# A change to a kernel

A Trainium2 kernel in Tile. Each change is traced through the code before it is run; then its result is given, and at the end why.

## The inputs

From the reference program:

~~~python
D_MODEL = 1024
BATCH = 1
SEQ = 2048
DEPTH = 1
DEC_BATCH = 8
DEC_SEQ = 1
PAST_LEN = 16384
PAGE_SIZE = 128
A_WIDTH = D_MODEL
A_GROUPS = 8
A_GROUP_DIM = A_WIDTH // A_GROUPS
A_CHUNK = 128
B_HEADS = 8
B_HEAD_DIM = D_MODEL // B_HEADS
B_KEY = B_HEADS * B_HEAD_DIM
B_VAL = B_HEADS * B_HEAD_DIM
CONV_W = 4
CONV_DIM = 2 * B_KEY + B_VAL
B_CHUNK = 64
IN_SIZES = (A_WIDTH, A_WIDTH, A_WIDTH, CONV_DIM, B_VAL, B_HEADS, B_HEADS, D_MODEL, D_MODEL)
IN_DIM = 3 * A_WIDTH + CONV_DIM + B_VAL + 2 * B_HEADS + 2 * D_MODEL
EPS = 1e-6
kernel_name = "hybrid_gmlp_gated_deltanet_decode_step"
_first_inputs = setup_inputs
_narrow_inputs = setup_inputs
~~~

The reference program's inputs, by name, type and shape:

~~~text
x_prompt: float32 [1, 2048, 1024]
x_sample: float32 [8, 1, 1024]
state_gdn: float32 [1, 8, 8, 128, 128]
state_conv: float32 [1, 8, 3, 3072]
pre_norm: float32 [1, 1024]
w_in: float32 [1, 1024, 9232]
gmlp_norm: float32 [1, 1024]
w_spatial: float32 [1, 8, 128, 128]
b_spatial: float32 [1, 8, 128]
conv_w: float32 [1, 4, 3072]
a_log: float32 [1, 8]
dt_bias: float32 [1, 8]
gdn_norm: float32 [1, 128]
w_proj_a: float32 [1, 1024, 1024]
w_proj_b: float32 [1, 1024, 1024]
w_out: float32 [1, 1024, 1024]
post_norm: float32 [1, 1024]
~~~

## The kernel

This version passes the check below. Parts that the changes do not touch are left out, as marked.

~~~python
from collections import deque
from contextlib import ExitStack
import concourse.bass as bass
from concourse import mybir
F32 = mybir.dt.float32
F32R = mybir.dt.float32r
I32 = mybir.dt.int32
AF = mybir.ActivationFunctionType
ALU = mybir.AluOpType
AX = mybir.AxisListType
PSUM = bass.MemoryType.PSUM
DRAM = bass.MemoryType.DRAM
P = 128
KB = 8
NH = 8
NS = 8
EPS = 1e-6
HALF = 1024
WT = [1024, 1032]
TB3 = [(0, 344), (344, 344), (688, 336)]
TBS = [[(0, 512), (512, 512)], [(0, 344), (344, 344), (688, 344)]]
STRIDE = 2850
PIN = True
def hybrid_step(tc, d):
    nc = tc.nc
    if PIN:
        mm = lambda *a, **k: tc.keep_in_program_order(nc.tensor.matmul(*a, **k))
        transpose = lambda *a, **k: tc.keep_in_program_order(nc.tensor.transpose(*a, **k))
    else:
        mm, transpose = nc.tensor.matmul, nc.tensor.transpose
    top = ExitStack()
    cp = top.enter_context(tc.tile_pool(name="cp", bufs=1))
    ap = top.enter_context(tc.tile_pool(name="apool", bufs=1))
    wp = top.enter_context(tc.tile_pool(name="wp", bufs=2))
    tp = top.enter_context(tc.tile_pool(name="tp", bufs=3))
    dp = top.enter_context(tc.tile_pool(name="dp", bufs=1, space=DRAM))
    pa = top.enter_context(tc.tile_pool(name="pa", bufs=3, space=PSUM))
    dma = nc.sync.dma_start
    def big():
        return tp.tile([P, 3, 344], F32, tag="big", name="big", bufs=4)
    flat = lambda t: t.rearrange("p a b -> p (a b)")
    cst = cp.tile([P, 4 * P + 48], F32, name="cst")
    dma(cst, d["cst"])
    ident = cst[:, 0:P]
    uinc = cst[:, P:2 * P]
    ustr = cst[:, 2 * P:3 * P]
    ones = uinc[:, P - 1:P].to_broadcast([P, P])
    maskadd = cst[:, 3 * P:4 * P]
    fold = cst[0:32, 4 * P:4 * P + 16]
    idc = cst[:, 4 * P + 16:4 * P + 48]
    vecs = cp.tile([P, 17], F32, name="vecs")
    dma(vecs, d["vecs"])
    preg = vecs[:, 0:8]
    gmlpg = vecs[:, 8:16]
    gdng = vecs[:, 16:17]
    hb = cp.tile([P, 32], F32, name="hb")
    dma(hb, d["hvec"].partition_broadcast(P))
    dtb = hb[:, 8:16]
    ws00 = hb[:, 16:24]
    bs0 = hb[:, 24:32]
    convw = cp.tile([P, 24, 4], F32, name="convw")
    dma(convw, d["convw"])
    nea = cp.tile([P, 8], F32, name="nea")
    S = cp.tile([P, NH, P], F32, name="S")
    nc.gpsimd.memset(S, 0.0)
    hist = cp.tile([P, 24, 3], F32, name="hist")
    nc.gpsimd.memset(hist, 0.0)
    rx = cp.tile([P, 17], F32, name="rx")
    ssx = cp.tile([P, 17], F32, name="ssx")
    nc.gpsimd.memset(ssx[:, 16:17], 1.0)
    qs = cp.tile([P, 24, NS], F32, name="qs")
    zbs = cp.tile([P, NH, NS], F32, name="zbs")
    abs_d = dp.tile([NS, 16], F32, name="abs_d")
    nwt = cp.tile([P, 64], F32, name="nwt")
    m_sp = [[dp.tile([P, WT[f]], F32, name=f"m{f}_{g}") for g in range(8)] for f in range(2)]
    ya_sp = [dp.tile([8, P, WT[f]], F32, name=f"ya{f}") for f in range(2)]
    yb_sp = [dp.tile([8, P, WT[f]], F32, name=f"yb{f}") for f in range(2)]
    g_sp = [[[dp.tile([P, WT[f]], F32, name=f"g{f}_{s}_{j}") for j in range(8)] for s in range(2)] for f in range(2)]
    t1_sp = [[dp.tile([P, WT[f]], F32, name=f"t1{f}_{j}") for j in range(8)] for f in range(2)]
    mg_sp = [dp.tile([8, P, WT[f]], F32, name=f"mg{f}") for f in range(2)]
    gc_sp = [dp.tile([64, P], F32, name=f"gc{f}") for f in range(2)]
    def rsqrt(y, x, n, pp=P):
        t = nwt[:pp, :n]
        nc.vector.tensor_scalar(t.bitcast(I32), x.bitcast(I32), 1, None, ALU.logical_shift_right)
        nc.vector.tensor_scalar(y.bitcast(I32), t.bitcast(I32), -1, 0x5F3759DF, ALU.mult, ALU.add)
        for _ in range(3):
            nc.vector.tensor_tensor(t, y, y, ALU.mult)
            nc.vector.scalar_tensor_tensor(t, t, -0.5, x, ALU.mult, ALU.mult)
            nc.vector.scalar_tensor_tensor(y, t, 1.5, y, ALU.add, ALU.mult)
    bgq, chq, smq, cvq = deque(), deque(), deque(), deque()
    ended = set()
    def advance(q):
        while q:
            try:
                next(q[0])
                return True
            except StopIteration:
                q.popleft()
        return False
    def step():
        a = advance(chq)
        b = advance(smq)
        c = advance(cvq)
        return advance(bgq) or a or b or c
    def drain():
        while step():
            pass
    class Job:
        def __init__(self, w, acts, tbs, evac, pre=None, mid=None, m=P):
            self.w, self.acts, self.tbs, self.evac, self.pre, self.mid, self.m = w, acts, tbs, evac, pre, mid, m
            self.raw = self.hi = self.lo = self.ahead = None
        def last(self, b):
            return b == len(self.tbs) - 1
    def load(j):
        if j.raw is None:
            j.raw = wp.tile([P, KB, P], F32, tag="raw", name="raw", bufs=1)
            dma(j.raw[:, :, :j.m], j.w)
    def split(j):
        if j.hi is None:
            load(j)
            j.hi = wp.tile([P, KB, P], F32R, tag="hi", name="hi")
            j.lo = wp.tile([P, KB, P], F32R, tag="lo", name="lo")
            m = j.m
            nc.scalar.activation(j.hi[:, :, :m], j.raw[:, :, :m], AF.Copy)
            nc.vector.tensor_tensor(j.lo[:, :, :m], j.raw[:, :, :m], j.hi[:, :, :m].bitcast(F32), ALU.subtract)
    streamed = [0]
    def products(j, b):
        off, w = j.tbs[b]
        ah, al = j.acts
        ps = pa.tile([P, 512], F32, tag="acc", name="acc")
        out = ps[:j.m, :w]
        i = 0
        for k in range(KB):
            for wt, at in ((j.hi, ah), (j.hi, al), (j.lo, ah)):
                nc.tensor.matmul(out, wt[:, k, :j.m], at[:, k, off:off + w], start=(i == 0), stop=(i == 23))
                i += 1
                streamed[0] += w
# ... lines 138 to 141 left out
        if j.mid:
            j.mid(b)
    def run(groups):
        jobs = [j for g in groups for j in g]
        pos = 0
        for g in groups:
            for j in g:
                split(j)
                if j.pre:
                    j.pre()
            last = g[-1]
            nxt = jobs[pos + len(g): pos + len(g) + 2]
            for b in range(len(last.tbs)):
                if g[0].ahead:
                    g[0].ahead(b)
                for j in g:
                    if b == 0 and nxt:
                        load(nxt[0])
                    if len(g) == 1:
                        if b == 1 and nxt:
                            split(nxt[0])
                    elif j is last and j.last(b) and nxt:
                        split(nxt[0])
                    products(j, b)
            pos += len(g)
    def wblk(i):
        return d["w_blk"][i]
    def new_set(pool, pre):
        return [pool.tile([P, KB, 1032], F32R, name=pre + n) for n in "hl"]
    def split_into(at, k, src, off, w):
        nc.scalar.activation(at[0][:, k, off:off + w], src, AF.Copy)
        nc.vector.tensor_tensor(at[1][:, k, off:off + w], src, at[0][:, k, off:off + w].bitcast(F32), ALU.subtract)
    def pieces(w):
        n = 1032 // w
        return [(k0, min(n, KB - k0)) for k0 in range(0, KB, n)]
    def piece(n, w):
        return flat(big())[:, :n * w].rearrange("p (k t) -> p k t", t=w)
    def build_h(f, off, w, at):
        pr = pa.tile([P, 512], F32, tag="acc", name="pr")
        a = 0
        while a < w:
            tt = off + a
            ti, r = divmod(tt, P)
            if f and tt >= HALF:
                n = NS
                col, r, pp = rx[0:NS, 16:17], 0, NS
            else:
                n = min(P - r, w - a, (HALF - tt))
                col, pp = rx[:, f * 8 + ti:f * 8 + ti + 1], P
            nc.tensor.matmul(pr[:, a:a + n], col.to_broadcast([pp, P]), ident[:pp, r:r + n], start=True, stop=True)
            a += n
        for k0, n in pieces(w):
            t = piece(n, w)
            dma(t, d[f"xT{f}"][k0:k0 + n, :, off:off + w].rearrange("k p t -> p k t"))
            for k in range(k0, k0 + n):
                tk = t[:, k - k0, :]
                nc.vector.scalar_tensor_tensor(tk, tk, preg[:, k:k + 1], pr[:, :w], ALU.mult, ALU.mult)
                split_into(at, k, tk, off, w)
    def src3(sp_):
        return lambda k, n, off, w: sp_[k:k + n, :, off:off + w].rearrange("k p t -> p k t")
    def build_y(src, off, w, at):
        for k0, n in pieces(w):
            t = piece(n, w)
            dma(t, src(k0, n, off, w))
            for k in range(k0, k0 + n):
                split_into(at, k, t[:, k - k0, :], off, w)
                yield
    def x_stats(i0, i1, pool, tag, bufs):
        for i in range(i0, i1):
            xt = pool.tile([P, 1024], F32, tag=tag, name="xt", bufs=bufs)
            if i < 16:
                dma(xt, d["x_tok"][i * P:(i + 1) * P, :])
                nc.scalar.activation(xt, xt, AF.Square, accum_out=ssx[:, i:i + 1])
            else:
                dma(xt[0:NS], d["x_smp"])
                nc.scalar.activation(xt[0:NS], xt[0:NS], AF.Square, accum_out=ssx[0:NS, 16:17])
            yield
        n = i1 - i0
        nc.vector.tensor_scalar(ssx[:, i0:i1], ssx[:, i0:i1], 1.0 / 1024, EPS, ALU.mult, ALU.add)
        rsqrt(rx[:, i0:i1], ssx[:, i0:i1], n)
        yield
    main = ExitStack()
    sp = main.enter_context(tc.tile_pool(name="sp", bufs=1, reuse_waits="tile"))
    pg = main.enter_context(tc.tile_pool(name="pg", bufs=1, space=PSUM))
    def btile(tag, dt=F32, shape=(P, 8, P)):
        return sp.tile(list(shape), dt, tag=tag, name=tag, bufs=2 if tag == "AT" else 1)
    BT = ["E", "G", "M", "AT", "Y", "NV"]
    abraw = cp.tile([P, KB, 16], F32, name="abraw")
    dma(abraw, d["w_ab"])
    abw = cp.tile([P, KB, 32], F32R, name="abw")
    nc.scalar.activation(abw[:, :, 0:16], abraw, AF.Copy)
    nc.vector.tensor_tensor(abw[:, :, 16:32], abraw, abw[:, :, 0:16].bitcast(F32), ALU.subtract)
    nc.scalar.activation(nea, hb[:, 0:8], AF.Exp)
    nc.vector.tensor_scalar(nea, nea, -1.0, None, ALU.mult)
    class ABJob:
        pass
    hc = [{}, {}]
    def ab_products(off, w, at, ab_sb):
        ps = pa.tile([P, 512], F32, tag="acc", name="acc")
        for k in range(KB):
            for i, t in enumerate(at):
                nc.tensor.matmul(ps[0:32, :w], abw[:, k, :], t[:, k, off:off + w], start=(k == 0 and i == 0), stop=(k == KB - 1 and i == 1))
        nc.scalar.activation(ab_sb[:, off:off + w], ps[0:32, :w], AF.Copy)
    def decays(f, ab_sb):
        def hct(n):
            t = sp.tile([P, 64], F32, tag=n, name=n, bufs=2)
            hc[f][n] = t
            return t
        pc = pg.tile([P, 512], F32, tag="tr", name="pc")
        for n in range(8):
            mm(pc[:, n * 16:(n + 1) * 16], ab_sb[:, n * P:(n + 1) * P], fold, start=True, stop=True)
        if f:
            mm(pc[0:NS, 128:144], ab_sb[:, HALF:HALF + NS], fold, start=True, stop=True)
            st = sp.tile([NS, 16], F32, tag="st", name="st")
            nc.vector.tensor_copy(st, pc[0:NS, 128:144])
# ... lines 257 to 259 left out
        beta, g = hct("beta"), hct("g")
        v3 = lambda t: t.rearrange("p (n h) -> p n h", h=8)
        nc.vector.tensor_tensor(v3(g), pv[:, :, 0:8], dtb.unsqueeze(1).to_broadcast([P, 8, 8]), ALU.add)
        nc.scalar.activation(v3(beta), pv[:, :, 8:16], AF.Exp, scale=-1.0)
        softplus_sigmoid(g, beta, nea.unsqueeze(1).to_broadcast([P, 8, 8]), v3)
        yield
        pc = pg.tile([P, 512], F32, tag="tr", name="pc")
        mm(pc[:, 0:64], uinc, g, start=True, stop=True)
        mm(pc[:, 64:128], ustr, g, start=True, stop=True)
        gcol, neg, edl = hct("gcol"), hct("neg"), hct("edl")
        nc.vector.tensor_copy(gcol, pc[:, 0:64])
        nc.scalar.activation(neg, pc[:, 0:64], AF.Exp)
        nc.scalar.activation(edl, pc[:, 64:128], AF.Exp)
        nc.vector.tensor_scalar(neg, neg, -1.0, None, ALU.mult)
        yield
        pc = pg.tile([P, 512], F32, tag="tr", name="pc")
        transpose(pc[0:64, 0:P], gcol, ident)
        gr = sp.tile([64, P], F32, tag="gr", name="gr")
# ... lines 278 to 280 left out
    def softplus_sigmoid(g, beta, neab, v3):
        pp, w = g.shape[0], g.shape[1]
        s = sp.tile([P, 64], F32, tag="sg0", name="sg0")[:pp, :w]
        s2 = sp.tile([P, 64], F32, tag="sg1", name="sg1")[:pp, :w]
        p = sp.tile([P, 64], F32, tag="sg2", name="sg2")[:pp, :w]
        e = sp.tile([P, 64], F32, tag="sg3", name="sg3")[:pp, :w]
        nc.vector.tensor_scalar(beta, beta, 1.0, None, ALU.add)
        nc.vector.reciprocal(beta, beta)
        nc.vector.scalar_tensor_tensor(s, g, -1.0, g, ALU.mult, ALU.min)
        nc.scalar.activation(e, s, AF.Exp)
        nc.vector.tensor_scalar(s, e, 2.0, None, ALU.add)
        nc.vector.reciprocal(s, s)
        nc.vector.tensor_tensor(s, s, e, ALU.mult)
        nc.vector.tensor_tensor(s2, s, s, ALU.mult)
        nc.vector.tensor_scalar(p, s2, 1.0 / 15, None, ALU.mult)
        for c in (13, 11, 9, 7, 5, 3):
            nc.vector.scalar_tensor_tensor(p, p, 1.0 / c, s2, ALU.add, ALU.mult)
        nc.vector.scalar_tensor_tensor(p, p, 1.0, s, ALU.add, ALU.mult)
        nc.vector.tensor_scalar(g, g, 0.0, None, ALU.max)
        nc.vector.scalar_tensor_tensor(g, p, 2.0, g, ALU.mult, ALU.add)
        nc.vector.tensor_tensor(v3(g), v3(g), neab, ALU.mult)
    def v_rows(f, g, vT, vt, ssv):
        for gi in range(2):
            tr = pg.tile([P, 512], F32, tag="tr" if gi == 0 else "kq", name="vtr")
            for n in range(4):
                c = gi * 4 + n
                transpose(tr[:, n * P:(n + 1) * P], vT[:, c * P:(c + 1) * P], ident)
            nc.vector.tensor_copy(vt[:, gi * 4:gi * 4 + 4, :], tr.rearrange("p (n c) -> p n c", c=P))
            for n in range(4):
                c = gi * 4 + n
                junk = sp.tile([P, P], F32, tag="junk", name="junk", bufs=2)
                nc.scalar.activation(junk, tr[:, n * P:(n + 1) * P], AF.Square, accum_out=ssv[:, c * 8 + g:c * 8 + g + 1])
            yield
    def v_mix(f, vts, ssv, sv):
        xv = sp.tile([P, 8], F32, tag="xv", name="xv")
        rv = sp.tile([P, 8], F32, tag="rv", name="rv")
        nc.vector.tensor_reduce(xv, ssv.rearrange("p (n g) -> p n g", g=8), AX.X, ALU.add)
        nc.vector.tensor_scalar(xv, xv, 1.0 / 1024, EPS, ALU.mult, ALU.add)
        rsqrt(rv, xv, 8)
        yield
        if f:
            sq = sp.tile([P, 64], F32, tag="sq", name="sq")
            nc.scalar.activation(sq, sv.rearrange("p g b -> p (g b)"), AF.Square)
            pc = pg.tile([P, 512], F32, tag="tr", name="pc")
            for g in range(8):
                mm(pc[:, 0:NS], ones, sq[:, g * 8:g * 8 + 8], start=(g == 0), stop=(g == 7))
            xs = sp.tile([P, NS], F32, tag="xs", name="xs")
            rs = sp.tile([P, NS], F32, tag="rs", name="rs")
            nc.vector.tensor_scalar(xs, pc[:, 0:NS], 1.0 / 1024, EPS, ALU.mult, ALU.add)
            rsqrt(rs, xs, NS)
            nc.vector.tensor_tensor(sv, sv, rs.unsqueeze(1).to_broadcast([P, 8, NS]), ALU.mult)
            nc.vector.tensor_tensor(sv, sv, gmlpg.unsqueeze(2).to_broadcast([P, 8, NS]), ALU.mult)
            dma(d["o_vr"], sv)
            ms = sp.tile([P, 8, NS], F32, tag="ms", name="ms")
            nc.vector.tensor_tensor(ms, sv, ws00.unsqueeze(2).to_broadcast([P, 8, NS]), ALU.mult)
            nc.vector.tensor_tensor(ms, ms, bs0.unsqueeze(2).to_broadcast([P, 8, NS]), ALU.add)
            for g in range(8):
                dma(m_sp[f][g][:, HALF:HALF + NS], ms[:, g, :])
            yield
        for g in range(8):
            wst = sp.tile([P, P], F32, tag="r", name="wst", bufs=2)
            dma(wst, d["ws"][g])
            nc.gpsimd.affine_select(wst, wst, [[1, P]], ALU.is_ge, 0.0, base=0, channel_multiplier=-1)
            bb = sp.tile([P, P], F32, tag="w", name="bb", bufs=2)
            dma(bb, d["bs"][g:g + 1, :].partition_broadcast(P))
            nc.gpsimd.tensor_tensor(vts[g], vts[g], rv.unsqueeze(2).to_broadcast([P, 8, P]), ALU.mult)
            for _ in range(4 if g == 0 else 1):
                yield
            for gi in range(2):
                mx = pg.tile([P, 512], F32, tag="o" if gi == 0 else "kq", name="mx")
                for n in range(4):
                    mm(mx[:, n * P:(n + 1) * P], vts[g][:, gi * 4 + n, :], wst, start=True, stop=True)
                mo = sp.tile([P, 512], F32, tag="yT", name="mo", bufs=2)
                nc.vector.scalar_tensor_tensor(mo.rearrange("p (n t) -> p n t", t=P), mx.rearrange("p (n t) -> p n t", t=P), gmlpg[:, g:g + 1],
                                               bb.unsqueeze(1).to_broadcast([P, 4, P]), ALU.mult, ALU.add)
                dma(m_sp[f][g][:, gi * 512:(gi + 1) * 512], mo)
                yield
    def head(f, h, T):
        hcf = hc[f]
        col = lambda n, c: hcf[n][:, c * 8 + h:c * 8 + h + 1]
        kq = T["kq"]
        kT, qT = kq[:, 0, :], kq[:, 1, :]
        tk = lambda c: slice(c * P, (c + 1) * P)
        small = lambda n, bufs=1: sp.tile([P, 8], F32, tag="s_" + n, name="s_" + n, bufs=bufs)
        G, E = btile("G"), btile("E")
        dma(G, gc_sp[f].rearrange("(n h) t -> h n t", h=8)[h].partition_broadcast(P))
        ssk, ssq, so = small("ssk"), small("ssq"), small("so", 2)
        KD = sp.tile([P, 8, P], F32, tag="KD", name="KD", bufs=2)
        def turned(src, tag, gi):
            tr = pg.tile([P, 512], F32, tag=tag, name="trn")
            for n in range(4):
                transpose(tr[:, tk(n)], src[:, tk(gi * 4 + n)], ident)
            return tr
        def squares(tr, gi, acc):
            for n in range(4):
                c = gi * 4 + n
                junk = sp.tile([P, P], F32, tag="junk", name="junk", bufs=2)
                nc.scalar.activation(junk, tr[:, tk(n)], AF.Square, accum_out=acc[:, c:c + 1])
        for _ in range(0):
            yield
        yield
        for gi in range(2):
            tr = turned(kT, "tr", gi)
            squares(tr, gi, ssk)
            for n in range(4):
                c = gi * 4 + n
                nc.vector.tensor_scalar(KD[:, c, :], tr[:, tk(n)], col("edl", c), None, ALU.mult)
            yield
            squares(turned(qT, "kq", gi), gi, ssq)
            for c in range(gi * 4, gi * 4 + 4):
                tc.keep_in_program_order(nc.vector.scalar_tensor_tensor(E[:, c, :], G[:, c, :], col("gcol", c), maskadd, ALU.subtract, ALU.add))
            yield
        nk, bb, fe, rk, eg = small("nk"), small("bb", 2), small("fe", 2), small("rk"), small("eg", 2)
        nc.scalar.activation(E, E, AF.Exp)
        nc.scalar.activation(G, G, AF.Exp)
        nc.scalar.activation(eg, G[:, :, P - 1], AF.Copy)
        nc.vector.tensor_scalar(ssk, ssk, EPS, None, ALU.add)
        nc.vector.tensor_scalar(fe, ssq, EPS, EPS * P, ALU.add, ALU.mult)
        nc.vector.reciprocal(bb, ssk)
# ... lines 400 to 404 left out
        M, AT = btile("M"), btile("AT")
        parts = []
        def parted(c):
            kh = sp.tile([P, 2, P], F32R, tag="kh", name="kh", bufs=2)
            kl = sp.tile([P, 2, P], F32R, tag="kl", name="kl", bufs=2)
            nc.scalar.activation(kh, kq[:, :, tk(c)], AF.Copy)
            nc.gpsimd.tensor_tensor(kl, kq[:, :, tk(c)], kh.bitcast(F32), ALU.subtract)
            parts.append((kh, kl))
        parted(0)
        yield
        for c in range(8):
# ... lines 416 to 418 left out
            pk = pg.tile([P, 2, P], F32, tag="kq" if c % 2 else "tr", name="pk")
# ... lines 420 to 429 left out
        Yc = btile("Yc", shape=(P, 8, 32))
# ... lines 431 to 436 left out
        for l in range(31):
            bc = sp.tile([P, 8, 32], F32, tag="bc", name="bc", bufs=2)
# ... lines 439 to 448 left out
        Y = btile("Y")
        nc.gpsimd.memset(Y, 0.0)
        X2 = sp.tile([P, 8, 64], F32, tag="yT", name="X2", bufs=2)
        X, g2s = X2[0:64], X2
        nc.gpsimd.memset(X, 0.0)
        NV = btile("NV")
# ... lines 455 to 467 left out
        g1 = pg.tile([P, 8, 32], F32, tag="kq", name="g1")
# ... lines 469 to 475 left out
        p2 = pg.tile([P, 8, 32], F32, tag="kq", name="p2")
# ... lines 477 to 481 left out
        yt = sp.tile([32, 8, 32], F32, tag="Uc", name="yt")
# ... lines 483 to 487 left out
        g2 = pg.tile([P, 8, 64], F32, tag="kq", name="g2")
# ... lines 489 to 493 left out
        p3 = pg.tile([P, 8, 64], F32, tag="kq", name="p3")
# ... lines 495 to 499 left out
    def chain(f, h, kT, qT, KD, NV, AT, Y, zb, bb, fe, eg, so):
# ... lines 501 to 503 left out
        for gi in range(2):
            O = pg.tile([P, 4, P], F32, tag="o", name="O")
            for n in range(4):
                c = gi * 4 + n
                t = slice(c * P, (c + 1) * P)
                p1 = pg.tile([P, P], F32, tag="ch", name="p1", bufs=2)
                mm(p1, kT[:, t], Sh, start=True, stop=True)
                r = sp.tile([P, P], F32, tag="r", name="r", bufs=2)
                nc.vector.scalar_tensor_tensor(r, p1, col("neg", c), NV[:, c, :], ALU.mult, ALU.add)
                yield
                pz = pg.tile([P, P], F32, tag="ch", name="pz", bufs=2)
                mm(pz, Y[:, c, :], r, start=True, stop=True)
                mm(O[:, n, :], qT[:, t], Sh, start=True, stop=False)
                w = sp.tile([P, P], F32, tag="w", name="w", bufs=2)
                nc.scalar.activation(w, pz, AF.Copy, scale=bb[:, c:c + 1])
                yield
                pu = pg.tile([P, P], F32, tag="ch", name="pu", bufs=2)
# ... lines 521 to 524 left out
            OS = sp.tile([P, 4, P], F32, tag="OS", name="OS")
            rk = sp.tile([P, 4], F32, tag="s_rko", name="rko")
            cs = slice(gi * 4, gi * 4 + 4)
            for n in range(4):
                c = gi * 4 + n
                junk = sp.tile([P, P], F32, tag="junk", name="junk", bufs=2)
# ... lines 531 to 537 left out
            tr = pg.tile([P, 512], F32, tag="tr", name="otr")
            for n in range(4):
                transpose(tr[:, n * P:(n + 1) * P], OS[:, n, :], ident)
            yT = sp.tile([P, 512], F32, tag="yT", name="yT", bufs=2)
# ... lines 542 to 547 left out
    def conv_job(f, kind, h, acts, T, after=None):
        blk = kind * 8 + h
        st = {}
        def pre():
            if kind == 2:
                T["v"] = sp.tile([P, 1032], F32, tag="vT", name="vT")[:, 0:HALF]
            if kind == 1:
                T["kq"] = sp.tile([P, 2, HALF], F32, tag="kq", name="kq", bufs=2)
            st["raw"] = sp.tile([P, 3 + 1032], F32, tag="craw", name="craw", bufs=2)
            nc.gpsimd.tensor_copy(st["raw"][:, 0:3], hist[:, blk, :])
        def evac(b, ps, off, w):
            raw = st["raw"]
            nc.scalar.activation(raw[:, 3 + off:3 + off + w], ps[:, :w], AF.Copy)
            if not job.last(b):
                return
            nc.gpsimd.tensor_copy(hist[:, blk, :], raw[:, HALF:HALF + 3])
            if f:
                nc.gpsimd.tensor_copy(qs[:, blk, :], raw[:, HALF + 3:HALF + 3 + NS])
            cvq.append(conv(raw))
# ... lines 567 to 581 left out
    def zb_job(f, h, acts, T):
        def pre():
            T["zb"] = sp.tile([P, 1032], F32, tag="zb", name="zb", bufs=1)
        def evac(b, ps, off, w):
            zb = T["zb"]
            nc.scalar.activation(zb[:, off:off + w], ps[:, :w], AF.Silu)
            if b == 2 and f:
                nc.gpsimd.tensor_copy(zbs[:, h, :], zb[:, HALF:HALF + NS])
        return Job(wblk(48 + h), acts, TBS[f], evac, pre)
    def zu_jobs(f, g, acts):
        st = {}
        def pre():
            st["m"] = flat(big())
            dma(st["m"][:, :WT[f]], m_sp[f][g])
        def ez(b, ps, off, w):
            t = tp.tile([P, 512], F32, tag="t", name="t", bufs=2)
            nc.scalar.activation(t[:, :w], ps[:, :w], AF.Silu)
            m = st["m"][:, off:off + w]
            nc.gpsimd.tensor_tensor(m, m, t[:, :w], ALU.mult)
        def eu(b, ps, off, w):
            m = st["m"][:, off:off + w]
            nc.vector.tensor_tensor(m, ps[:, :w], m, ALU.mult)
            if job.last(b):
                dma(ya_sp[f][g], st["m"][:, :WT[f]])
        job = Job(wblk(g), acts, TBS[f], eu)
        return Job(wblk(16 + g), acts, TBS[f], ez, pre), job
    def gate_job(f, s, j, acts):
        st = {}
        def evac(b, ps, off, w):
            if b == 0:
                st["g"] = flat(big())
            nc.scalar.activation(st["g"][:, off:off + w], ps[:, :w], AF.Copy)
            if job.last(b):
                dma(g_sp[f][s][j], st["g"][:, :WT[f]])
        job = Job(wblk(56 + 8 * s + j), acts, TBS[f], evac)
        return job
    def v_job(f, g, acts, hs):
        st = {}
        def pre():
            st["v"] = sp.tile([P, 3 + 1032], F32, tag="craw", name="vT", bufs=2)
        def evac(b, ps, off, w):
            v = st["v"]
            nc.scalar.activation(v[:, off:off + w], ps[:, :w], AF.Copy)
            if job.last(b):
                if f:
                    nc.gpsimd.tensor_copy(hs["sv"][:, g, :], v[:, HALF:HALF + NS])
                bgq.append(v_rows(f, g, v, hs["vts"][g], hs["ssv"]))
        job = Job(wblk(8 + g), acts, TBS[f], evac, pre)
        return job
    def samples():
        while "E" not in ended:
            yield
        first = flat(btile("E"))
# ... lines 635 to 639 left out
        dma(d["o_cs"][:, :, 2, :], qs)
        cb = lambda i: convw[:, :, i:i + 1].to_broadcast([P, 24, NS])
        nc.vector.tensor_tensor(acc, xe[:, :, 0, :], cb(0), ALU.mult)
        for i in range(1, 4):
            nc.vector.tensor_tensor(t, xe[:, :, i, :] if i < 3 else qs, cb(i), ALU.mult)
            nc.vector.tensor_tensor(acc, acc, t, ALU.add)
        nc.scalar.activation(acc, acc, AF.Silu)
        yield
        pool = flat(btile("G"))
        used = [0]
        def cut(n):
            used[0] += n
            return pool[:, used[0] - n:used[0]]
        ab = cut(128).rearrange("p (b c) -> p b c", c=16)
        dma(ab, abs_d.partition_broadcast(P))
        g = cut(64)
        be = cut(64)
        hb3 = lambda x: x.rearrange("p (h b) -> p h b", b=NS)
        nc.vector.tensor_tensor(hb3(g), ab[:, :, 0:8].rearrange("p b h -> p h b"), dtb.unsqueeze(2).to_broadcast([P, 8, NS]), ALU.add)
        nc.scalar.activation(hb3(be), ab[:, :, 8:16].rearrange("p b h -> p h b"), AF.Exp, scale=-1.0)
        softplus_sigmoid(g, be, nea.unsqueeze(2).to_broadcast([P, 8, NS]), hb3)
        nc.scalar.activation(g, g, AF.Exp)
        yield
        sq = cut(128)
        qk = acc[:, 0:16, :].rearrange("p h b -> p (h b)")
        nc.scalar.activation(sq, qk, AF.Square)
        pc = pg.tile([P, 512], F32, tag="tr", name="pc")
        mm(pc[:, 0:128], ones, sq, start=True, stop=True)
        xs = cut(128)
        rs = pool[:, 0:128]
        nc.vector.tensor_scalar(xs, pc[:, 0:128], EPS, None, ALU.add)
        for i in range(2):
            rsqrt(rs[:, i * 64:i * 64 + 64], xs[:, i * 64:i * 64 + 64], 64)
        nc.vector.tensor_scalar(rs[:, 0:64], rs[:, 0:64], float(P) ** -0.5, None, ALU.mult)
        kqp = cut(128).rearrange("p (x two) -> p x two", two=2)
        nc.vector.tensor_tensor(kqp[:, :, 1], qk[:, 0:64], rs[:, 0:64], ALU.mult)
# ... lines 676 to 678 left out
        pd = pg.tile([P, 512], F32, tag="kq", name="pd")
        mm(pd[:, 0:64], ones, sq[:, 0:64], start=True, stop=True)
        kqd = cut(64)
        nc.vector.tensor_copy(kqd, pd[:, 0:64])
        yield
        while (1, NH - 2) not in ended:
            yield
        uv = cut(128).rearrange("p (x two) -> p x two", two=2)
        for h in range(NH):
            Ss = sp.tile([P, NS, P], F32, tag="craw", name="Ss", bufs=2)
# ... lines 689 to 691 left out
            pu = pg.tile([P, 512], F32, tag="tr", name="pu")
            for b in range(NS):
                i = h * NS + b
                mm(pu[:, 2 * b:2 * b + 2], Ss[:, b, :], kqp[:, i, :], start=True, stop=True)
            nc.vector.tensor_copy(uv[:, h * NS:(h + 1) * NS, :], pu[:, 0:16].rearrange("p (x two) -> p x two", two=2))
            yield
# ... lines 698 to 700 left out
        nc.vector.tensor_tensor(de, uv[:, :, 0], g, ALU.mult)
        nc.vector.tensor_tensor(de, vv, de, ALU.subtract)
        nc.vector.tensor_tensor(de, de, be, ALU.mult)
        nc.vector.tensor_tensor(o, uv[:, :, 1], g, ALU.mult)
        nc.vector.tensor_tensor(kqd, kqd, de, ALU.mult)
        nc.vector.tensor_tensor(o, o, kqd, ALU.add)
        pt = pg.tile([P, 512], F32, tag="tr", name="pt")
        transpose(pt[0:64, 0:P], de, ident)
        dr = sp.tile([64, P], F32, tag="gr", name="dr")
        nc.vector.tensor_copy(dr, pt[0:64, 0:P])
        de_d = dp.tile([64, P], F32, name="de_d")
# ... lines 712 to 714 left out
        po = pg.tile([P, 512], F32, tag="kq", name="po")
        mm(po[:, 0:64], ones, sq[:, 0:64], start=True, stop=True)
        nc.vector.tensor_scalar(xs[:, 0:64], po[:, 0:64], 1.0 / P, EPS, ALU.mult, ALU.add)
        rsqrt(rs[:, 0:64], xs[:, 0:64], 64)
# ... lines 719 to 723 left out
        dbs = sp.tile([P, 2, HALF], F32, tag="kq", name="dbs", bufs=2)
        def fetch(h):
            Ss = sp.tile([P, NS, P], F32, tag="craw", name="Ss", bufs=2)
            dma(Ss, d["st_gdn"][h])
            db = dbs[:, h % 2, :].rearrange("p (b v) -> p b v", v=P)
            dma(db, de_d[h * NS:(h + 1) * NS, :].partition_broadcast(P))
            return Ss, db
        nxt = fetch(0)
        for _ in range(3):
            yield
        for h in range(NH):
            Ss, db = nxt
            hs = slice(h * NS, (h + 1) * NS)
            nc.gpsimd.tensor_tensor(Ss, Ss, g[:, hs].unsqueeze(2).to_broadcast([P, NS, P]), ALU.mult)
            yield
            if h < NH - 1:
                nxt = fetch(h + 1)
            yield
            for b in range(NS):
# ... lines 743 to 748 left out
    A = new_set(ap, "A")
    B = [None, None]
    def before(job, go):
        p0 = job.pre
        def pre():
            go()
            if p0:
                p0()
        job.pre = pre
    def half(f):
        st = {"vts": []}
        def first():
            st["ab"] = flat(big())[0:32]
            st["ssv"] = sp.tile([P, 64], F32, tag="ssv", name="ssv")
            st["sv"] = sp.tile([P, 8, NS], F32, tag="sv", name="sv") if f else None
        def vt_tile(g):
            if g < 6:
                return btile(BT[g])
            if g == 6:
                return sp.tile([P, 8, P], F32, tag="KD", name="vt6", bufs=2)
            return sp.tile([P, 1032], F32, tag="zb", name="vt7", bufs=1)[:, 0:HALF].rearrange("p (n c) -> p n c", c=P)
        vj = [v_job(f, g, A, st) for g in range(8)]
        for g in range(8):
            before(vj[g], lambda g=g: st["vts"].append(vt_tile(g)))
        before(vj[0], first)
        def ab_first(b):
            ab_products(*vj[0].tbs[b], A, st["ab"])
            if vj[0].last(b):
                bgq.append(decays(f, st["ab"]))
        vj[0].mid = ab_first
        groups = [[vj[0], vj[1]]] + [[j] for j in vj[2:]]
        free = []
        for g in range(8):
            free += list(zu_jobs(f, g, A))
            free += [gate_job(f, 0, g, A), gate_job(f, 1, g, A)]
        def mix():
            bgq.append(v_mix(f, st["vts"], st["ssv"], st["sv"]))
            if f == 0:
                smq.append(x_stats(8, 17, sp, "vT", 1))
        late_zb = []
        for h in range(NH):
            T = {}
            def after(h=h, T=T):
                bgq.append(head(f, h, T))
                if f and h == NH - 1:
                    smq.append(samples())
            js = [conv_job(f, 1, h, A, T), conv_job(f, 0, h, A, T, after), conv_job(f, 2, h, A, T)]
            js[2:2] = late_zb
            late_zb = [zb_job(f, h, A, T)]
            if h == 0:
                before(js[0], mix)
            js += free[h * 3:h * 3 + 3]
            if h == NH - 1:
                js += late_zb + free[24:]
            groups += [[j] for j in js]
        def turn(b):
            if f == 0:
                build_h(1, *TBS[1][b], A)
            else:
                for _ in build_y(src3(ya_sp[0]), *TB3[b], A):
                    pass
        if f == 0:
            for j in groups[0] + groups[-1]:
                j.tbs = TB3
        groups[-1][-1].mid = turn
        return groups
    all_groups = half(0) + half(1)
    g0 = all_groups[0]
    for _ in x_stats(0, 3, sp, "kq", 2):
        pass
    load(g0[0])
    build_h(0, *TB3[0], A)
    for j in g0:
        split(j)
    rest = x_stats(3, 8, sp, "kq", 2)
    def ahead(b):
        if b == 0:
            for _ in rest:
                pass
        else:
            build_h(0, *TB3[b], A)
    g0[0].ahead = ahead
    def gate_tiles(f, s, j):
        g = late_pools["e"].tile([P, 1032], F32, tag="g", name="g", bufs=2)
        dma(g[:, :WT[f]], g_sp[f][s][j])
        return g
    def pa_job(f, j, acts):
        st = {}
        def pre():
            st["g"] = gate_tiles(f, 0, j) if "e" in late_pools else sp.tile([P, 1032], F32, tag="craw", name="g", bufs=2)
            if "e" not in late_pools:
                dma(st["g"][:, :WT[f]], g_sp[f][0][j])
        def evac(b, ps, off, w):
            t = st["g"][:, off:off + w]
            nc.scalar.activation(t, t, AF.Sigmoid)
            nc.vector.tensor_tensor(t, t, ps[:, :w], ALU.mult)
            if job.last(b):
                dma(t1_sp[f][j], st["g"][:, :WT[f]])
        job = Job(d["w_pa"][j], acts, TBS[f], evac, pre)
        return job
    def pb_job(f, j, acts):
        st = {}
        def pre():
            st["g"] = gate_tiles(f, 1, j)
            st["u"] = late_pools["e"].tile([P, 1032], F32, tag="u", name="u", bufs=2)
            dma(st["u"][:, :WT[f]], t1_sp[f][j])
        def evac(b, ps, off, w):
            t, u = st["g"][:, off:off + w], st["u"][:, off:off + w]
            nc.scalar.activation(t, t, AF.Sigmoid)
            nc.vector.tensor_tensor(t, t, ps[:, :w], ALU.mult)
            nc.gpsimd.tensor_tensor(t, t, u, ALU.add)
            if job.last(b):
                dma(mg_sp[f][j], st["g"][:, :WT[f]])
        job = Job(d["w_pb"][j], acts, TBS[f], evac, pre)
        return job
    late = ExitStack()
    late_pools = {}
    def refill(at, src, f):
        def go():
            drain()
            for off, w in TBS[f]:
                bgq.append(build_y(src, off, w, at))
        return go
    def open_late():
        drain()
        main.close()
        B[:] = new_set(late.enter_context(tc.tile_pool(name="bp", bufs=1, reuse_waits="tile")), "B")
        late_pools["e"] = late.enter_context(tc.tile_pool(name="ep", bufs=2, reuse_waits="tile"))
    ra = refill(B, src3(yb_sp[0]), 0)
    def first_b():
        open_late()
        dma(d["o_cp"], hist)
        ra()
    def out_job(f, i, acts):
        m = P if i < 8 else NS
        st = {}
        def pre():
            if "o" not in late_pools:
                drain()
                late_pools["o"] = late_pools["e"]
                late_pools["postg"] = late_pools["o"].tile([P, 1024], F32, name="postg", bufs=1)
                dma(late_pools["postg"], d["postg"].partition_broadcast(P))
            pgb = late_pools["o"]
            st["x"] = pgb.tile([P, 1032], F32, tag="g", name="x", bufs=2)[:, 0:1024]
            r0 = f * HALF + i * P
            dma(st["x"][:m], d["x_tok"][r0:r0 + P, :] if i < 8 else d["x_smp"])
            st["o"] = pgb.tile([P, 1032], F32, tag="u", name="ob", bufs=2)[:, 0:1024]
            st["ss"] = pgb.tile([P, 4], F32, tag="ss", name="ss", bufs=2)
        def evac(b, ps, off, w):
            o, ss, x = st["o"], st["ss"], st["x"]
            pgb, postg = late_pools["o"], late_pools["postg"]
            junk = pgb.tile([P, 512], F32, tag="jk", name="jk", bufs=2)
            nc.scalar.activation(junk[:m, :w], ps[:m, :w], AF.Square, accum_out=ss[:m, b:b + 1])
            nc.vector.tensor_tensor(o[:m, off:off + w], ps[:m, :w], postg[:m, off:off + w], ALU.mult)
            if job.last(b):
                tot = pgb.tile([P, 2], F32, tag="tot", name="tot", bufs=2)
# ... lines 905 to 908 left out
                r0 = f * HALF + i * P
                dma(d["o_y"][r0:r0 + P, :] if i < 8 else d["o_ys"], o[:m])
        job = Job(mg_sp[f][:, :, i * P:i * P + m].rearrange("j p t -> p j t"), acts, TBS[0], evac, pre, m=m)
        return job
    def chained(js, k, go):
        before(js[k], go)
        return js
    tail = chained([pa_job(0, j, A) for j in range(8)], 2, first_b)
    tail[0].tbs = TB3
    tail += chained([pb_job(0, j, B) for j in range(8)], 0, refill(A, src3(ya_sp[1]), 1))
    tail += chained([pa_job(1, j, A) for j in range(8)], 0, refill(B, src3(yb_sp[1]), 1))
    tail += chained([pb_job(1, j, B) for j in range(8)], 0,
                    refill(A, lambda k, n, off, w: d["w_out"][:, k:k + n, off:off + w], 0))
    tail += [out_job(f, i, A) for f in range(2) for i in range(8 + f)]
    run(all_groups + [[j] for j in tail])
    late.close()
    top.close()
_OUTS = {
# ... lines 927 to 929 left out
def kernel(**inputs):
# ... lines 931 to 937 left out
    c = np.ascontiguousarray
    t3 = lambda m: m.T.reshape(8, 128, -1)
    w = a["w_in"][0]
    blocks = lambda m: m.reshape(8, 128, -1, 128).transpose(2, 1, 0, 3)
    w72 = np.concatenate([w[:, :7168], w[:, 7184:]], axis=1)
    idx = np.arange(128)
# ... lines 944 to 946 left out
    cst = np.concatenate([
        np.eye(128, dtype=f4), (idx[:, None] <= idx[None, :]).astype(f4), (idx[:, None] > idx[None, :]).astype(f4),
        np.where(idx[:, None] <= idx[None, :], f4(0), f4(-1e30)).astype(f4),
        fold, np.tile(np.eye(32, dtype=f4), (4, 1)),
    ], axis=1)
    arr = {
        "xT0": t3(x[:1024]), "xT1": t3(np.concatenate([x[1024:], xs], axis=0)),
        "x_tok": x, "x_smp": xs,
        "w_blk": blocks(w72), "w_ab": w[:, 7168:7184].reshape(8, 128, 16).transpose(1, 0, 2),
        "w_pa": blocks(a["w_proj_a"][0]), "w_pb": blocks(a["w_proj_b"][0]),
        "w_out": a["w_out"][0].reshape(8, 128, 1024).transpose(1, 0, 2),
        "vecs": np.concatenate([a["pre_norm"][0].reshape(8, 128).T, a["gmlp_norm"][0].reshape(8, 128).T, a["gdn_norm"][0].reshape(1, 128).T], axis=1),
        "hvec": np.concatenate([a["a_log"][0], a["dt_bias"][0], a["w_spatial"][0][:, 0, 0], a["b_spatial"][0][:, 0]]),
        "convw": a["conv_w"][0].reshape(4, 24, 128).transpose(2, 1, 0),
        "ws": a["w_spatial"][0].transpose(0, 2, 1), "bs": a["b_spatial"][0],
        "st_conv": a["state_conv"][0].reshape(8, 3, 24, 128).transpose(3, 2, 1, 0),
        "st_gdn": a["state_gdn"][0].transpose(1, 2, 0, 3),
        "postg": a["post_norm"][0], "cst": cst,
    }
    nc = bacc.Bacc("TRN2", target_bir_lowering=False, num_devices=1)
    d = {}
    for k in arr:
        arr[k] = c(arr[k])
        d[k] = nc.dram_tensor("in_" + k, arr[k].shape, mybir.dt.from_np(arr[k].dtype), kind="ExternalInput").ap()
    for k, s in _OUTS.items():
        d[k] = nc.dram_tensor("out_" + k, s, F32, kind="ExternalOutput").ap()
# ... lines 973 to 985 left out
~~~

## The check

Each version is built for the chip and then run in the instruction-level simulator with its race detector on. The run must end, and the outputs must be finite and agree with the reference within bounds. A version can fail by a data race, a semaphore race, a deadlock, NaN or inf, wrong values, a read of memory that it has not written, or a refusal by the build. The simulator fills memory that was never written with NaN and refuses most reads of bytes that still belong to an earlier tile. Tile gives a tile its slot at its first write; tiles of one tag take their slots in the order in which the code first writes them, while other ready work may be reordered; a deadlock over slots is found when the kernel is built.

## Change 1, to the kernel above

~~~diff
--- before.py
+++ after.py
@@ -17,6 +17,7 @@
 EPS = 1e-6
 HALF = 1024
 WT = [1024, 1032]
+TBV = [(0, 256), (256, 384), (640, 384)]
 TB3 = [(0, 344), (344, 344), (688, 336)]
 TBS = [[(0, 512), (512, 512)], [(0, 344), (344, 344), (688, 344)]]
 STRIDE = 2850
@@ -40,7 +41,6 @@
         return tp.tile([P, 3, 344], F32, tag="big", name="big", bufs=4)
     flat = lambda t: t.rearrange("p a b -> p (a b)")
     cst = cp.tile([P, 4 * P + 48], F32, name="cst")
-    dma(cst, d["cst"])
     ident = cst[:, 0:P]
     uinc = cst[:, P:2 * P]
     ustr = cst[:, 2 * P:3 * P]
@@ -49,17 +49,14 @@
     fold = cst[0:32, 4 * P:4 * P + 16]
     idc = cst[:, 4 * P + 16:4 * P + 48]
     vecs = cp.tile([P, 17], F32, name="vecs")
-    dma(vecs, d["vecs"])
     preg = vecs[:, 0:8]
     gmlpg = vecs[:, 8:16]
     gdng = vecs[:, 16:17]
     hb = cp.tile([P, 32], F32, name="hb")
-    dma(hb, d["hvec"].partition_broadcast(P))
     dtb = hb[:, 8:16]
     ws00 = hb[:, 16:24]
     bs0 = hb[:, 24:32]
     convw = cp.tile([P, 24, 4], F32, name="convw")
-    dma(convw, d["convw"])
     nea = cp.tile([P, 8], F32, name="nea")
     S = cp.tile([P, NH, P], F32, name="S")
     nc.gpsimd.memset(S, 0.0)
@@ -168,15 +165,23 @@
         return d["w_blk"][i]
     def new_set(pool, pre):
         return [pool.tile([P, KB, 1032], F32R, name=pre + n) for n in "hl"]
-    def split_into(at, k, src, off, w):
+    def split_into(at, k, src, off, w, eng=nc.vector):
         nc.scalar.activation(at[0][:, k, off:off + w], src, AF.Copy)
-        nc.vector.tensor_tensor(at[1][:, k, off:off + w], src, at[0][:, k, off:off + w].bitcast(F32), ALU.subtract)
+        eng.tensor_tensor(at[1][:, k, off:off + w], src, at[0][:, k, off:off + w].bitcast(F32), ALU.subtract)
     def pieces(w):
         n = 1032 // w
         return [(k0, min(n, KB - k0)) for k0 in range(0, KB, n)]
     def piece(n, w):
         return flat(big())[:, :n * w].rearrange("p (k t) -> p k t", t=w)
-    def build_h(f, off, w, at):
+    def build_h(f, off, w, at, start=False):
+        todo = deque(pieces(w))
+        def fetch():
+            k0, n = todo.popleft()
+            t = piece(n, w)
+            dma(t, d[f"xT{f}"][k0:k0 + n, :, off:off + w].rearrange("k p t -> p k t"))
+            return k0, n, t
+        got = deque(fetch() for _ in range(2))
+        yield
         pr = pa.tile([P, 512], F32, tag="acc", name="pr")
         a = 0
         while a < w:
@@ -190,13 +195,17 @@
                 col, pp = rx[:, f * 8 + ti:f * 8 + ti + 1], P
             nc.tensor.matmul(pr[:, a:a + n], col.to_broadcast([pp, P]), ident[:pp, r:r + n], start=True, stop=True)
             a += n
-        for k0, n in pieces(w):
-            t = piece(n, w)
-            dma(t, d[f"xT{f}"][k0:k0 + n, :, off:off + w].rearrange("k p t -> p k t"))
+        while got:
+            k0, n, t = got.popleft()
             for k in range(k0, k0 + n):
                 tk = t[:, k - k0, :]
                 nc.vector.scalar_tensor_tensor(tk, tk, preg[:, k:k + 1], pr[:, :w], ALU.mult, ALU.mult)
-                split_into(at, k, tk, off, w)
+                split_into(at, k, tk, off, w, nc.gpsimd if start and k % 2 else nc.vector)
+            if todo:
+                got.append(fetch())
+    def run_all(gen):
+        for _ in gen:
+            pass
     def src3(sp_):
         return lambda k, n, off, w: sp_[k:k + n, :, off:off + w].rearrange("k p t -> p k t")
     def build_y(src, off, w, at):
@@ -206,9 +215,9 @@
             for k in range(k0, k0 + n):
                 split_into(at, k, t[:, k - k0, :], off, w)
                 yield
-    def x_stats(i0, i1, pool, tag, bufs):
+    def x_stats(i0, i1, tile):
         for i in range(i0, i1):
-            xt = pool.tile([P, 1024], F32, tag=tag, name="xt", bufs=bufs)
+            xt = tile(i)
             if i < 16:
                 dma(xt, d["x_tok"][i * P:(i + 1) * P, :])
                 nc.scalar.activation(xt, xt, AF.Square, accum_out=ssx[:, i:i + 1])
@@ -227,14 +236,7 @@
         return sp.tile(list(shape), dt, tag=tag, name=tag, bufs=2 if tag == "AT" else 1)
     BT = ["E", "G", "M", "AT", "Y", "NV"]
     abraw = cp.tile([P, KB, 16], F32, name="abraw")
-    dma(abraw, d["w_ab"])
     abw = cp.tile([P, KB, 32], F32R, name="abw")
-    nc.scalar.activation(abw[:, :, 0:16], abraw, AF.Copy)
-    nc.vector.tensor_tensor(abw[:, :, 16:32], abraw, abw[:, :, 0:16].bitcast(F32), ALU.subtract)
-    nc.scalar.activation(nea, hb[:, 0:8], AF.Exp)
-    nc.vector.tensor_scalar(nea, nea, -1.0, None, ALU.mult)
-    class ABJob:
-        pass
     hc = [{}, {}]
     def ab_products(off, w, at, ab_sb):
         ps = pa.tile([P, 512], F32, tag="acc", name="acc")
@@ -784,7 +786,7 @@
         def mix():
             bgq.append(v_mix(f, st["vts"], st["ssv"], st["sv"]))
             if f == 0:
-                smq.append(x_stats(8, 17, sp, "vT", 1))
+                smq.append(x_stats(8, 17, lambda i: sp.tile([P, 1032], F32, tag="vT", name="xt")[:, 0:1024]))
         late_zb = []
         for h in range(NH):
             T = {}
@@ -803,30 +805,50 @@
             groups += [[j] for j in js]
         def turn(b):
             if f == 0:
-                build_h(1, *TBS[1][b], A)
+                run_all(build_h(1, *TBS[1][b], A))
             else:
                 for _ in build_y(src3(ya_sp[0]), *TB3[b], A):
                     pass
         if f == 0:
-            for j in groups[0] + groups[-1]:
-                j.tbs = TB3
+            for j in groups[0]:
+                j.tbs = TBV
+            groups[-1][-1].tbs = TB3
         groups[-1][-1].mid = turn
         return groups
     all_groups = half(0) + half(1)
     g0 = all_groups[0]
-    for _ in x_stats(0, 3, sp, "kq", 2):
-        pass
+    def x_tile(i):
+        tag, bufs = [("kq", 2), ("kq", 2), ("M", 1), ("Y", 1), ("NV", 1), ("craw", 2), ("kq", 2), ("kq", 2)][i]
+        return sp.tile([P, 1024], F32, tag=tag, name="xt", bufs=bufs)
+    stats = [x_stats(0, 2, x_tile), x_stats(2, 5, x_tile), x_stats(5, 8, x_tile)]
+    blocks = [build_h(0, *t, A, True) for t in TBV]
+    next(stats[0])
+    next(stats[0])
+    dma(cst, d["cst"])
+    dma(vecs, d["vecs"])
+    next(blocks[0])
     load(g0[0])
-    build_h(0, *TB3[0], A)
-    for j in g0:
-        split(j)
-    rest = x_stats(3, 8, sp, "kq", 2)
+    next(stats[0])
+    run_all(blocks[0])
+    split(g0[0])
+    dma(abraw, d["w_ab"])
+    nc.scalar.activation(abw[:, :, 0:16], abraw, AF.Copy)
+    nc.vector.tensor_tensor(abw[:, :, 16:32], abraw, abw[:, :, 0:16].bitcast(F32), ALU.subtract)
+    run_all(stats[1])
+    split(g0[1])
     def ahead(b):
-        if b == 0:
-            for _ in rest:
-                pass
-        else:
-            build_h(0, *TB3[b], A)
+        if b == 1:
+            next(blocks[1])
+            for _ in range(3):
+                next(stats[2])
+            run_all(blocks[1])
+            run_all(stats[2])
+        if b == 2:
+            run_all(blocks[2])
+            dma(hb, d["hvec"].partition_broadcast(P))
+            dma(convw, d["convw"])
+            nc.scalar.activation(nea, hb[:, 0:8], AF.Exp)
+            nc.vector.tensor_scalar(nea, nea, -1.0, None, ALU.mult)
     g0[0].ahead = ahead
     def gate_tiles(f, s, j):
         g = late_pools["e"].tile([P, 1032], F32, tag="g", name="g", bufs=2)
~~~

### Trace

1. The hunks in the diff's order.
 - New constant `TBV = [(0, 256), (256, 384), (640, 384)]`.
 - The loads of `cst`, `vecs`, `hb` and `convw` leave the top of the kernel.
 - `split_into` gains an `eng` argument, so its subtraction may run on GpSimd.
 - `build_h` becomes a generator. It fetches two `big` tiles, yields, does the `pr` matmuls, then consumes pieces while fetching more. `run_all` is new.
 - `x_stats` takes its tile from a callable.
 - The `w_ab` load, the `abw` split and the `nea` computation move out, and `ABJob` goes.
 - `mix` passes a lambda that gives a `vT` tile of 1032 columns, sliced to 1024.
 - `turn` uses `run_all`. `groups[0]` gets `TBV`, while only the last job of the last group keeps `TB3`.
 - The start-up is rewritten. `x_tile` spreads statistics tiles over tags `kq`, `M`, `Y`, `NV` and `craw`, and `ahead` now works at b = 1 and b = 2.

2. Block geometry. 256 + 384 + 384 = 1024, and the boundaries 256 and 640 are multiples of 128. Block 0 uses `rx` columns 0 and 1, block 1 uses 2 to 4, block 2 uses 5 to 7. `pieces(256)` has n = 4 and gives (0,4),(4,4), 1024 columns each. `pieces(384)` has n = 2 and gives four pieces of 768 columns. `pieces(344)` gives three of at most 1032. All fit the `big` tile's 1032 columns, and `fetch() for _ in range(2)` never empties the deque too early. 384 columns of fp32 are 1536 bytes, within one PSUM bank.

3. Are the statistics ready for each block? `stats[0]` is `x_stats(0, 2, x_tile)`: two `next` calls do tiles 0 and 1, and the third runs `rsqrt` on `rx[:, 0:2]` before `run_all(blocks[0])`. `run_all(stats[1])` gives columns 2 to 4 before `ahead(1)` runs block 1. `run_all(stats[2])` in `ahead(1)` gives columns 5 to 7 before `run_all(blocks[2])` in `ahead(2)`. The program order is right; the tiles behind it need their own step.

4. Do the moved loads precede their readers? `dma(cst, ...)` and `dma(vecs, ...)` stand before `run_all(blocks[0])`, the first reader of `ident` and `preg`. `abraw` and `abw` are written before `run`, hence before `ab_products`. `hb` and `nea` are written in `ahead(2)`, and `decays` is queued from `ab_first` only when `vj[0].last(b)`, which is b = 2, after `ahead(2)`. The same call loads `convw` before any conv job. These close.

5. Is the GpSimd subtraction legal? `eng.tensor_tensor(at[1]..., src, at[0]...)` has `src` in a `big` tile and both others in the `A` set, all SBUF. The PSUM operand `pr` is read only by `nc.vector.scalar_tensor_tensor`. The Trainium skill's PSUM page bars GpSimd from PSUM only, so this closes.

6. Slots of `big`, bufs=4. During group 0, `st["ab"]` holds one from its first write in `ab_products` at b = 0. `build_h` keeps two fetched tiles, and the next fetch follows the processing of the oldest. At `turn`, the gate job's `st["g"]` holds one while `build_h` holds two. At most three are needed at once, so a fourth slot remains and nothing locks.

7. Slots of `raw`, `hi` and `lo`. `split(g0[0])` and `split(g0[1])` use the two `hi` and `lo` slots, and `raw` (bufs=1) is reused after the first split's reads. `run` calls `split` again, but `j.hi` is set. At b = 0 `load(nxt[0])` reuses `raw`. The split of the next job comes at `j is last and j.last(b)`, as the `run` text orders it: its `hi` would wait for `vj[0]`, whose products at b = 2 are already issued. This closes.

8. Slots of the statistics tiles. Tiles 0 and 1 take the two `kq` slots and tiles 2, 3, 4 take `M`, `Y`, `NV`. All these are finished by their own Square, before the `vt` tiles of groups 2 and up use those tags. Tiles 6 and 7 take `kq` again once tiles 0 and 1 are squared. Tile 5 takes `("craw", 2)`. Who else owns `craw` at that moment?

9. `v_job.pre` does `st["v"] = sp.tile([P, 3 + 1032], F32, tag="craw", name="vT", bufs=2)`, for `vj[0]` and for `vj[1]`, since `groups = [[vj[0], vj[1]]] + ...`. The slot is taken at the first write, which is `nc.scalar.activation(v[:, off:off + w], ps[:, :w], AF.Copy)` in `evac`. The loop in `run` goes:
 - b = 0: `ahead(0)` does nothing. `products(vj[0], 0)` writes columns 0 to 255 of v0, which takes the first `craw` slot. `products(vj[1], 0)` writes v1, which takes the second. (The call of `evac` lies in the lines left out of `products`; its b argument and the test `b == 0` in `gate_job` show one call per block.)
 - b = 1: `ahead(1)` calls `next(blocks[1])`, then `next(stats[2])` with i = 5. `x_tile(5)` is the third `craw` tile, first written by `dma(xt, d["x_tok"][640:768])`.
 Two slots are held, so that load needs v0 or v1 released.

10. When can v0 be released? Its last readers are the `v_rows` transposes `vT[:, c * P:(c + 1) * P]` for c = 0 to 7, queued only at `job.last(b)`, b = 2. They and the b = 2 `evac` write of columns 640 to 1023 need the products over `A[:, :, 640:1024]`. v1 has the same need.
 Those columns of `A` come from `blocks[2]`, whose `pr` matmul for token 640 uses `rx[:, 5:6]`. That column is written by the `rsqrt` closing `x_stats(5, 8, x_tile)`, whose input `ssx[:, 5:6]` is the accumulator output of the Square over tile 5.
 So tile 5 waits for a `craw` slot, the slot waits for the last use of v0 or v1, and that use waits for tile 5's statistic.

11. Could reordering escape it? Tiles of one tag are first written in code order, so xt5 cannot overtake v0 and v1. Every other link is a true data dependency. The earlier code kept all start-up statistics on `kq`, which no v job holds, and finished them at b = 0. The suspicion stands on every schedule.

12. Remaining places. `mix` gives a `vT` tile matching the 1032 columns of the conv job's, and `xt[0:NS]` still slices it properly. `turn` exhausts the generator. The last group keeps `TB3` through its only job. No further fault is found in them.

13. Weighing. One fault is certain: the circular wait over the two `craw` slots. It is a slot deadlock, so the build should find it before any values exist. The forecast is a deadlock.

Verdict before the run: it deadlocks (chance of passing: 4 in 100).

### Result

The version deadlocked.

~~~text
DeadlockException: Deadlock detected!
Tile Yc_2882 (needed by I-2887, InstTensorCopy from kernel.py::436) is waiting for a slot of tag 'Yc' (without tag= or offset=, a tile's tag is its name) of pool 'sp' (bufs=1); all of that tag's slots are held by Yc_1967.
Tile hi_546 (needed by I-548, InstActivation from kernel.py::121) is waiting for a slot of tag 'hi' (without tag= or offset=, a tile's tag is its name) of pool 'wp' (bufs=2); all of that tag's slots are held by hi_223, hi_253.
Tile xt_339 (needed by I-340, InstDMACopy from kernel.py::222) is waiting for a slot of tag 'craw' of pool 'sp' (bufs=2); all of that tag's slots are held by vT_260, vT_262.
Tile raw_615 (needed by I-616, InstDMACopy from kernel.py::114) is waiting for a slot of tag 'raw' (without tag= or offset=, a tile's tag is its name) of pool 'wp' (bufs=1); all of that tag's slots are held by raw_263.
Tile big_484 (needed by I-485, InstDMACopy from kernel.py::181) is waiting for a slot of tag 'big' (without tag= or offset=, a tile's tag is its name) of pool 'tp' (bufs=4); all of that tag's slots are held by big_257, big_462, big_464, big_476.
Tile wst_1399 (needed by I-1400, InstDMACopy from kernel.py::344) is waiting for a slot of tag 'r' of pool 'sp' (bufs=2); all of that tag's slots are held by wst_1261, wst_1358.
Tile bb_1402 (needed by I-1403, InstDMACopy from kernel.py::347) is waiting for a slot of tag 'w' of pool 'sp' (bufs=2); all of that tag's slots are held by bb_1264, bb_1361.
If the tiles on a line above must be live at the same time, raise bufs= for their tag or give some of them another tag.
  line 995, in kernel: with tile.TileContext(nc) as tc:
~~~

## Trying a fix

Steps 9 and 10 found this: `xt_339`, needed by I-340, is tile 5; `vT_260` and `vT_262`, holding both `craw` slots, are v0 and v1. Tile 5 needs a tag that no v job holds; `kq` already serves tiles 0, 1, 6 and 7.

~~~diff
--- before.py
+++ after.py
@@ -819,5 +819,5 @@
     g0 = all_groups[0]
     def x_tile(i):
-        tag, bufs = [("kq", 2), ("kq", 2), ("M", 1), ("Y", 1), ("NV", 1), ("craw", 2), ("kq", 2), ("kq", 2)][i]
+        tag, bufs = [("kq", 2), ("kq", 2), ("M", 1), ("Y", 1), ("NV", 1), ("kq", 2), ("kq", 2), ("kq", 2)][i]
         return sp.tile([P, 1024], F32, tag=tag, name="xt", bufs=bufs)
     stats = [x_stats(0, 2, x_tile), x_stats(2, 5, x_tile), x_stats(5, 8, x_tile)]
~~~

Tiles 5, 6 and 7 now take `kq` after tiles 0 and 1, whose Squares depend on no v job; tile 7 waits only for one earlier tile's Square. The pool gains no tag or size. The other lines of the message look like work stalled behind block 2. The remaining risk is a fault in the new `build_h` or the moved loads that the deadlock hid; the printed counts show none. Chance of passing: 88 in 100.

The patched version passed the check.

The run confirms the patch for this check; the patched version was not run on a chip. It cures the fault: tile 5 no longer needs a `craw` slot, and the rest of the change stays. Tiles 5, 6 and 7 now share the two `kq` slots, so the load of tile 7 waits for the Square of an earlier one of them. The check found no other fault.

## Why change 1 failed

The deciding rule, from the stated check, is that a tile takes its slot at its first write, in code order within a tag; the message shows both `craw` slots still held by v0 and v1 while tile 5 waits for one. Before the change the start-up statistics used `kq` alone, whose slots fall free after each Square without any v job. The patch restores that independence for tile 5, so the circle is removed, not hidden.

On a chip. The build stops while the instructions are being ordered, so no program exists and nothing reaches a chip.

The trace in hindsight. Steps 8 to 11 decided it, and the message bears them out. Step 9 rested on the left-out call of `evac` in `products`; the two holders in the message support it. Step 6's count of three `big` tiles needed at once is not contradicted: the four held are likely there because `blocks[2]` is stalled. The patched version passes, which for this check answers the risk named before its run, a fault in the new `build_h` or the moved loads, though no run tested those hunks alone.

To carry over. When a tile borrows a tag that other work uses, list the tiles of that tag that the code writes before it, and check that one of the tag's slots can be had without waiting for a last use that depends on the borrowing tile.
